# A change to a kernel

A Trainium2 kernel in Tile for eight cores. Each change is traced through the code before it is run; then its result is given, and at the end why.

## The inputs

From the reference program:

~~~python
D_MODEL = 1024
BATCH = 1
SEQ = 512
DEPTH = 2
MEM_LEN = 256
HEAD_DIM = 64
DA_HEADS = 4
DA_V_DIM = 2 * HEAD_DIM
GQ_HEADS = 8
GQ_KV_HEADS = 2
GQ_REP = GQ_HEADS // GQ_KV_HEADS
MX_HEADS = 4
MX_HEAD_DIM = 128
BRANCH_W = 512
N_BRANCHES = 3
GRID_W = 64
ROPE_THETA = 10000.0
Q_BLOCK = 128
NORM_EPS = 1e-6
N_GROUPS = 4
EXPERTS_PER_GROUP = 8
N_EXPERTS = N_GROUPS * EXPERTS_PER_GROUP
TOP_K = 2
D_EXPERT = 512
MOE_BLOCK = 128
IN_WIDTHS = (DA_HEADS * 2 * HEAD_DIM,
             DA_HEADS * 2 * HEAD_DIM,
             DA_HEADS * DA_V_DIM,
             GQ_HEADS * HEAD_DIM,
             GQ_KV_HEADS * HEAD_DIM,
             GQ_KV_HEADS * HEAD_DIM,
             MX_HEADS * MX_HEAD_DIM,
             N_BRANCHES * D_MODEL)
D_IN = sum(IN_WIDTHS)
kernel_name = 'hybrid_diffattn_axialgqa_memxattn_hiermoe'
F32 = jnp.float32
_drawn_inputs = setup_float32
def setup_float32(seed: int = 0) -> dict:
    key = jax.random.key(0)
    ks = jax.random.split(key, 32)
    def nrm(k, shape, scale):
        return jax.random.normal(k, shape, F32) * scale
    def gain(k, shape):
        return 1.0 + 0.02 * jax.random.normal(k, shape, F32)
    D = D_MODEL
    return {
        'x': nrm(ks[0], (BATCH, SEQ, D), 1.0),
        'mem': nrm(ks[1], (BATCH, MEM_LEN, D), 1.0),
        'mem_norm_g': gain(ks[2], (D,)),
        'w_mem_kv': nrm(ks[3], (D, 2 * MX_HEADS * MX_HEAD_DIM), D ** -0.5),
        'norm1_g': gain(ks[4], (DEPTH, D)),
        'w_in': nrm(ks[5], (DEPTH, D, D_IN), D ** -0.5),
        'lam_q1': nrm(ks[6], (DEPTH, HEAD_DIM), 0.1),
        'lam_k1': nrm(ks[7], (DEPTH, HEAD_DIM), 0.1),
        'lam_q2': nrm(ks[8], (DEPTH, HEAD_DIM), 0.1),
        'lam_k2': nrm(ks[9], (DEPTH, HEAD_DIM), 0.1),
        'subln_g': gain(ks[10], (DEPTH, DA_V_DIM)),
        'q_norm_g': gain(ks[11], (DEPTH, HEAD_DIM)),
        'k_norm_g': gain(ks[12], (DEPTH, HEAD_DIM)),
        'w_up_a': nrm(ks[13], (DEPTH, BRANCH_W, D), BRANCH_W ** -0.5),
        'w_up_b': nrm(ks[14], (DEPTH, BRANCH_W, D), BRANCH_W ** -0.5),
        'w_up_c': nrm(ks[15], (DEPTH, BRANCH_W, D), BRANCH_W ** -0.5),
        'w_out': nrm(ks[16], (DEPTH, D, D), D ** -0.5),
        'norm2_g': gain(ks[17], (DEPTH, D)),
        'w_router_group': nrm(ks[18], (DEPTH, D, N_GROUPS), D ** -0.5),
        'b_router_group': nrm(ks[19], (DEPTH, N_GROUPS), 0.01),
        'w_router_expert': nrm(ks[20], (DEPTH, D, N_EXPERTS), D ** -0.5),
        'b_router_expert': nrm(ks[21], (DEPTH, N_EXPERTS), 0.01),
        'w_exp_gate': nrm(ks[22], (DEPTH, N_EXPERTS, D, D_EXPERT), D ** -0.5),
        'w_exp_up': nrm(ks[23], (DEPTH, N_EXPERTS, D, D_EXPERT), D ** -0.5),
        'w_exp_down': nrm(ks[24], (DEPTH, N_EXPERTS, D_EXPERT, D), D_EXPERT ** -0.5),
        'final_norm_g': gain(ks[25], (D,)),
    }
def setup_float32(seed=0):
    import zlib
    import numpy as np
    out = dict(_drawn_inputs(seed))
    spreads = {}
    factors = {'mem_norm_g': 4.774,
     'q_norm_g': 5.048,
     'k_norm_g': 5.954,
     'b_router_group': 4.12,
     'b_router_expert': 3.202,
     'final_norm_g': 7.845,
     'lam_q2': 4.334,
     'subln_g': 2.837}
    for name, (base, spread) in spreads.items():
        noise = np.random.default_rng([zlib.crc32(name.encode()), seed]).standard_normal(out[name].shape)
        drawn = base * np.exp(spread * noise) if base else spread * noise
        out[name] = __import__('jax').numpy.asarray(drawn.astype(out[name].dtype))
    for name, factor in factors.items():
        out[name] = (out[name] * factor).astype(out[name].dtype)
    return out
def setup_inputs():
    return {k: jnp.asarray(v).astype(jnp.bfloat16) for k, v in setup_float32(0).items()}
~~~

## The kernel

This version passes the check below. Parts that the changes do not touch are left out, as marked.

~~~python
import math
import numpy as np
import concourse.bass as bass
import concourse.tile as tile
from concourse import mybir
F16 = mybir.dt.float16
BF = mybir.dt.bfloat16
F32 = mybir.dt.float32
I32 = mybir.dt.int32
AF = mybir.ActivationFunctionType
ALU = mybir.AluOpType
AX = mybir.AxisListType
ET = mybir.EngineType
RG = [list(range(8))]
EPS = 1e-6
ALL = (ET.Pool, ET.Activation, ET.PE, ET.DVE, ET.SP)
def input_shard_spec():
    return {"x": (None, ("core_a", "core_b", "hbm"), None)}
def _tables():
    tok = 4 * np.arange(128)[:, None] + np.arange(4)[None, :]
    inv1 = 10000.0 ** (-np.arange(0, 64, 2) / 64.0)
    a1 = tok[:, :, None] * inv1
    inv2 = 10000.0 ** (-np.arange(0, 32, 2) / 32.0)
    a2 = np.concatenate([(tok // 64)[:, :, None] * inv2, (tok % 64)[:, :, None] * inv2], -1)
    def blocks(a):
        c, s = np.cos(a), np.sin(a)
        return np.stack([np.concatenate([c, c], -1), np.concatenate([-s, s], -1)], 1)
    return np.ascontiguousarray(np.stack([blocks(a1), blocks(a2)])).astype(np.float16)
def kernel(tc, ins, outs):
    nc = tc.nc
    PE, V, A, G, SP = nc.tensor, nc.vector, nc.scalar, nc.gpsimd, nc.sync
    DEP = mybir.DependencyInfo(mybir.DependencyClass.Sync, mybir.DependencyReason.DATA)
    def after(a, b):
        tc.add_manual_dep(a.ins, b.ins.name, DEP, reason="gate")
# ... lines 35 to 66 left out
    small[:, 0:16] = np.tile(64.0 + 128.0 * np.arange(4), 4)[None, :]
    small[:, 16:21] = np.arange(5)
    d_small = nc.inline_tensor(small, "small")
    with (
        tc.sbuf_pool(name="cp", bufs=1) as cp,
        tc.sbuf_pool(name="wp", bufs=1) as wp,
        tc.sbuf_pool(name="sp", bufs=1) as sb,
# ... lines 74 to 76 left out
    ):
        def ps32(name="ps", shape=(128, 512)):
            return psp.tile(list(shape), F32, name=name, tag="ps")
        def ps16(name="pt", shape=(128, 1024)):
            return psp.tile(list(shape), F16, name=name, tag="ps")
        def S(shape, dt, name, tag=None):
            return sb.tile(shape, dt, name=name, tag=tag or name)
        recent = []
        def load(out, in_, gate=None, deep=3):
            m = SP.dma_start(out=out, in_=in_)
            if gate is not None:
                after(m, gate)
            if len(recent) >= deep:
                after(m, recent[-deep])
            recent.append(m)
            return m
        xb = S([64, 1024], BF, "xb", "mp")
        SP.dma_start(out=xb[:], in_=ins["x"][0])
        c_all = cp.tile([128, 768], F16, name="c_all")
        SP.dma_start(out=c_all[:], in_=d_cst[:, :])
        idn = c_all[:, 0:128]
        upp = c_all[:, 128:256]
        sel_r = c_all[:, 256:512].rearrange("p (t s) -> p t s", t=4)
        iota = c_all[:, 512:640]
        ones = c_all[:, 640:768]
        graw = cp.tile([42, 128], BF, name="graw")
        A.dma_start(out=graw[0:16, :], in_=ins["norm1_g"][:, :].rearrange("l (k p) -> (l k) p", p=128))
        A.dma_start(out=graw[16:32, :], in_=ins["norm2_g"][:, :].rearrange("l (k p) -> (l k) p", p=128))
        A.dma_start(out=graw[32:40, :], in_=ins["mem_norm_g"][:].rearrange("(k p) -> k p", p=128))
        A.dma_start(out=graw[40:42, :], in_=ins["subln_g"][:, :])
        w4 = wp.tile([128, 8, 512], BF, name="w4")
        wg = wp.tile([128, 8, 384], BF, name="wg")
        wup = wp.tile([128, 12, 128], BF, name="wup")
        wo = wp.tile([128, 1024], BF, name="wo")
        xg_ = wp.tile([128, 4, 8, 512], BF, name="w_eg")
        xu_ = wp.tile([128, 4, 8, 512], BF, name="w_eu")
        xd_ = wp.tile([128, 4, 4, 1024], BF, name="w_ed")
        def w_in(l):
            return ins["w_in"][l].rearrange("(k p) c -> p k c", p=128)
        def load_qkv(l, half=None, gate=None, deep=3):
            for kh in (range(2) if half is None else (half,)):
                for lo, n, off in ((0, 128, sp_q), (128, 64, sp_ka), (192, 64, sp_kb), (256, 64, sp_va), (320, 64, sp_vb)):
                    load(w4[:, 4 * kh:4 * kh + 4, lo:lo + n], w_in(l)[:, 4 * kh:4 * kh + 4, bass.ds(off, n)], gate, deep)
        def load_cq(l, gate=None):
            load(w4[:, :, 384:512], w_in(l)[:, :, bass.ds(sp_pair * 128 + 2304, 128)], gate)
        def load_gates(l, gate=None):
            v = ins["w_in"][l].rearrange("(k p) c -> p k c", p=128)
            for b in range(3):
                load(wg[:, :, 128 * b:128 * b + 128], v[:, :, bass.ds(sp_pid * 128 + 2816 + 1024 * b, 128)], gate)
        def load_mid(l, gate=None):
            for b, nm in enumerate(("w_up_a", "w_up_b", "w_up_c")):
                load(wup[:, 4 * b:4 * b + 4, :], ins[nm][l].rearrange("(f p) c -> p f c", p=128)[:, :, bass.ds(sp_pid * 128, 128)], gate)
            load(wo[:], ins["w_out"][l, bass.ds(sp_pid * 128, 128), :], gate)
        def expert_loads(l):
            for nms in (("w_exp_gate", "w_exp_up"), ("w_exp_down",)):
                for j in range(4):
                    for nm in nms:
                        dst = dict(w_exp_gate=xg_, w_exp_up=xu_, w_exp_down=xd_)[nm]
                        vw = ins[nm][l, bass.ds(sp_pid + 8 * j, 1)].rearrange("o (k p) c -> p (o k) c", p=128)
                        n = vw.shape[1] // 4
                        for h in range(4):
                            yield dst[:, j, n * h:n * h + n, :], vw[:, n * h:n * h + n, :]
        queues = [expert_loads(l) for l in range(2)]
        def load_exp(l, n, gate=None):
            for _ in range(n):
                nxt = next(queues[l], None)
                if nxt:
                    load(nxt[0], nxt[1], gate, 5)
        memb = xd_[:, 3, 0:2, :]
        wmk = xd_[:, 3, 2:4, :].rearrange("p a (b c) -> p (a b) c", c=256)
        tyt = cp.tile([128, 16], F32, name="tyt")
        tR = cp.tile([128, 2, 4, 64], F16, name="tR")
        gqk = cp.tile([128, 2, 2, 64], BF, name="gqk")
        SP.dma_start(out=gqk[:, :, 0], in_=ins["q_norm_g"][:, :].partition_broadcast(128))
        SP.dma_start(out=gqk[:, :, 1], in_=ins["k_norm_g"][:, :].partition_broadcast(128))
        load(memb, ins["mem"][0].rearrange("(t p) d -> p t d", p=128), None, 99)
        load_qkv(0, 0, None, 99)
        lamv = S([128, 4, 2, 64], BF, "lamv", "y16b")
        wr_raw = S([128, 2, 8, 36], BF, "wr_raw", "gy")
        brow = cp.tile([64, 2, 36], BF, name="brow")
        sml = cp.tile([128, 24], F32, name="sml")
        g2r = cp.tile([64, 1024], BF, name="g2r")
        def rest_loads(gate):
            after(SP.dma_start(out=tyt[:], in_=d_ty[bass.ds(sp_gqa, 1)].rearrange("o p c -> p (o c)")), gate)
            SP.dma_start(out=tR[:], in_=d_rope[bass.ds(sp_gqa, 1)].rearrange("o p s t e -> p (o s) t e"))
            load_cq(0, gate)
            wmv_ = ins["w_mem_kv"][:, :].rearrange("(k p) c -> p k c", p=128)
            load(wmk[:, :, 0:128], wmv_[:, :, bass.ds(sp_pair * 128, 128)], gate)
            load(wmk[:, :, 128:256], wmv_[:, :, bass.ds(sp_pair * 128 + 512, 128)], gate)
            load_gates(0)
            for i, nm in enumerate(("lam_q1", "lam_k1", "lam_q2", "lam_k2")):
                SP.dma_start(out=lamv[:, i], in_=ins[nm][:, :].partition_broadcast(128))
            load_mid(0)
            SP.dma_start(out=g2r[:], in_=ins["norm2_g"][0].partition_broadcast(64))
            load_exp(0, 12)
            for l in range(2):
                SP.dma_start(out=wr_raw[:, l, :, 0:4], in_=ins["w_router_group"][l].rearrange("(k p) c -> p k c", p=128))
                SP.dma_start(out=wr_raw[:, l, :, 4:36], in_=ins["w_router_expert"][l].rearrange("(k p) c -> p k c", p=128))
            SP.dma_start(out=brow[:, :, 0:4], in_=ins["b_router_group"][:, :].partition_broadcast(64))
            SP.dma_start(out=brow[:, :, 4:36], in_=ins["b_router_expert"][:, :].partition_broadcast(64))
            SP.dma_start(out=sml[:], in_=d_small[:, :])
        mhalf = cp.tile([128, 8], F32, name="mhalf")
        V.memset(mhalf[:], -0.5)
        junk = cp.tile([128, 8], F16, name="junk")
        A.activation(out=junk[:], in_=mhalf[:], func=AF.Square)
        x16f = cp.tile([128, 1024], F16, name="x16")
        V.memset(x16f[64:128, :], 0.0)
        x16 = x16f[0:64, :]
        V.tensor_copy(out=x16, in_=xb[:])
        gcol = cp.tile([128, 42], F32, name="gcol")
        def gains():
            ps = ps32("psg")
            PE.matmul(ps[:, 0:42], lhsT=graw[:], rhs=idn[0:42, 0:42], start=True, stop=True)
            V.tensor_copy(out=gcol[:], in_=ps[:, 0:42])
        def warm(n):
            ps = ps32("psw")
            for _ in range(n):
                PE.matmul(ps[:], lhsT=idn, rhs=c_all[:, 0:512], start=True, stop=True)
        def rstd_of(ss, n, cols, scale, nm):
            ms = S([n, cols], F32, "ms" + nm)
            V.tensor_scalar(out=ms[:], in0=ss, scalar1=scale, scalar2=EPS, op0=ALU.mult, op1=ALU.add)
            r = S([n, cols], F32, "rs" + nm)
            G.tensor_tensor(out=r[:], in0=ms[:], in1=mhalf[0:n, 0:cols], op=ALU.pow)
            return r
        def x_rstd(srcs, copy=False):
            ss = S([64, 2], F32, "ss")
            for h in range(2):
                sq = S([64, 512], F16, f"sq{h}", ("sqh", "ptm_")[h])
                if h and not copy:
                    V.scalar_tensor_tensor(out=sq[:], in0=srcs[h], scalar=1.0, in1=srcs[h], op0=ALU.mult, op1=ALU.mult, accum_out=ss[:, h:h + 1])
                    continue
                A.activation(out=sq[:], in_=srcs[h], func=AF.Square, accum_out=ss[:, h:h + 1])
            if copy:
                V.tensor_copy(out=x16[:, 0:512], in_=srcs[0])
            st = S([64, 1], F32, "st")
            V.tensor_scalar(out=st[:], in0=ss[:, 0:1], scalar1=1024.0 * EPS, scalar2=None, op0=ALU.add)
            ms = S([64, 1], F32, "msx")
            V.tensor_scalar(out=ms[:], in0=ss[:, 1:2], scalar1=st[:], scalar2=1.0 / 1024, op0=ALU.add, op1=ALU.mult)
            r = S([64, 1], F32, "rsx")
            G.tensor_tensor(out=r[:], in0=ms[:], in1=mhalf[0:64, 0:1], op=ALU.pow)
            if copy:
                V.tensor_copy(out=x16[:, 512:1024], in_=srcs[1])
            return r
        gsub, wr, mco = {}, {}, {}
        tB = cp.tile([128, 2, 4, 4, 64], F16, name="tB")
        def prep_rope(l):
            if l == 0:
                V.tensor_scalar(out=gqk[:], in0=gqk[:], scalar1=tyt[:, 0:1], scalar2=tyt[:, 1:2], op0=ALU.mult, op1=ALU.add)
            t = tB
            for b in range(4):
                gv = gqk[:, l, b // 2]
                V.tensor_tensor(out=t[:, 0, :, b], in0=tR[:, 0], in1=gv.unsqueeze(1).to_broadcast([128, 4, 64]), op=ALU.mult)
                for h in range(2):
                    V.tensor_tensor(out=t[:, 1, :, b, 32 * h:32 * h + 32], in0=tR[:, 1, :, 32 * h:32 * h + 32],
                                    in1=gv[:, 32 - 32 * h:64 - 32 * h].unsqueeze(1).to_broadcast([128, 4, 32]), op=ALU.mult)
        def prep_lam():
            lp = S([128, 2, 2, 64], F32, "lp", "dgm")
            for i in range(2):
                V.tensor_tensor(out=lp[:, i], in0=lamv[:, 2 * i], in1=lamv[:, 2 * i + 1], op=ALU.mult)
            ls = cp.tile([128, 2, 2], F32, name="ls")
            V.reduce_sum(out=ls[:], in_=lp[:], axis=AX.X)
            A.activation(out=ls[:], in_=ls[:], func=AF.Exp)
            for l in range(2):
                li = 0.8 - 0.6 * math.exp(-0.3 * l)
                t = cp.tile([128, 1], F32, name=f"nlam{l}")
                V.tensor_tensor(out=t[:], in0=ls[:, 1, l:l + 1], in1=ls[:, 0, l:l + 1], op=ALU.subtract)
                V.tensor_scalar(out=t[:], in0=t[:], scalar1=-li, scalar2=None, op0=ALU.add)
                m = cp.tile([128, 4], F32, name=f"mco{l}")
                V.scalar_tensor_tensor(out=m[:], in0=tyt[:, 10:14], scalar=t[:], in1=tyt[:, 6:10], op0=ALU.mult, op1=ALU.add)
                mco[l] = m
                g_ = cp.tile([128, 1], F32, name=f"gsub{l}")
                V.tensor_scalar(out=g_[:], in0=gcol[:, 40 + l:41 + l], scalar1=1.0 - li, scalar2=tyt[:, 1:2], op0=ALU.mult, op1=ALU.mult)
                V.tensor_tensor(out=g_[:], in0=g_[:], in1=tyt[:, 0:1], op=ALU.add)
                gsub[l] = g_
        bias = cp.tile([64, 2, 36], F32, name="bias")
        def prep_router():
            for l in range(2):
                w_ = cp.tile([128, 8, 36], F16, name=f"wr{l}")
                gl = gcol[:, 16 + 8 * l:24 + 8 * l]
                V.tensor_tensor(out=w_[:, :, 0:4], in0=wr_raw[:, l, :, 0:4], in1=gl.unsqueeze(2).to_broadcast([128, 8, 4]), op=ALU.mult)
                for j in range(4):
                    V.tensor_tensor(out=w_[:, :, 4:36].rearrange("p k (c j) -> p k c j", j=4)[:, :, :, j],
                                    in0=wr_raw[:, l, :, 4 + 8 * j:12 + 8 * j],
                                    in1=gl.unsqueeze(2).to_broadcast([128, 8, 8]), op=ALU.mult)
                wr[l] = w_
            V.tensor_copy(out=bias[:, :, 0:4], in_=brow[:, :, 0:4])
            for l in range(2):
                V.tensor_copy(out=bias[:, l, 4:36].rearrange("p (c j) -> p c j", j=4),
                              in_=brow[:, l, 4:36].rearrange("p (j c) -> p c j", j=4))
        v_sb = cp.tile([128, 4, 129], F16, name="v_sb")
        V.memset(v_sb[:, :, 128:129], 1.0)
        mv_sb = cp.tile([128, 2, 128], F16, name="mv_sb")
        mkT = cp.tile([128, 256], F16, name="mkT")
        cq_ = cp.tile([128, 2, 6], F32, name="cumq")
        V.memset(cq_[:], 0.0)
        mhz = cp.tile([128, 1], F32, name="mhz")
        V.memset(mhz[:], 0.0)
        zero = cp.tile([128, 1], F16, name="zero")
        V.memset(zero[:], 0.0)
        sqr = cp.tile([128, 2, 3, 65], BF, name="sqr")
        V.memset(sqr[:, :, :, 64:65], EPS)
        qz = cp.tile([128, 2, 512], F16, name="qz")
# ... lines 279 to 281 left out
        def h_send(l, get_r):
            dg = S([64, 64], F16, "dg")
            hT = [S([128, 8, 64, 4], F16, f"hT{h}", f"hx{h}") for h in range(2)]
            with tc.collective(replica_groups=RG, shared_outs=[hT[0][:], hT[1][:]], sems=2) as cc:
                r = get_r()
                V.tensor_scalar(out=dg[:], in0=idn[0:64, 0:64], scalar1=r[:], scalar2=None, op0=ALU.mult)
                for h in range(2):
                    ps = ps32("psh", (128, 4, 64))
                    for k in range(4):
                        PE.matmul(ps[:, k], lhsT=x16[:, 512 * h + 128 * k:512 * h + 128 * k + 128], rhs=dg[:], start=True, stop=True)
                    msg = S([128, 64, 4], F16, f"hmsg{h}", ("cqs", "om")[h])
                    m = V.tensor_tensor(out=msg[:], in0=ps[:].rearrange("p k t -> p t k"),
                                    in1=gcol[:, 8 * l + 4 * h:8 * l + 4 * h + 4].unsqueeze(1).to_broadcast([128, 64, 4]), op=ALU.mult)
                    cc.remote_dma_broadcast_einops(hT[h][:], msg[:], remote_sem=cc.sems[h], repeat="R p t k -> S p R t k")
                    if l == 0 and h == 1:
                        load_qkv(0, 1, m, 99)
                if l:
                    warm(5)
                else:
                    for _ in range(2):
                        mark["mT"] = next(mem_steps)
                for h in range(2):
                    cc.wait_inc(cc.sems[h], 16, acquire=[hT[h][:]])
            return [t[:].rearrange("p r (u t) k -> p t (r u) k", t=4) for t in hT]
        def mem_norm():
            ss = cp.tile([128, 2], F32, name="mss")
            sq = S([128, 1024], F16, "msq", "mp")
            A.activation(out=sq[:], in_=memb[:, 0], func=AF.Square, accum_out=ss[:, 0:1])
            sq = S([128, 1024], F16, "msq1", "t1")
            V.scalar_tensor_tensor(out=sq[:], in0=memb[:, 1], scalar=1.0, in1=memb[:, 1], op0=ALU.mult, op1=ALU.mult, accum_out=ss[:, 1:2])
            r = rstd_of(ss[:], 128, 2, 1.0 / 1024, "mem")
            yield
            dm = S([128, 2, 128], F16, "dm", "mn")
            for t in range(2):
                V.tensor_scalar(out=dm[:, t], in0=idn, scalar1=r[:, t:t + 1], scalar2=None, op0=ALU.mult)
            mT = S([128, 8, 256], F16, "mT", "y16a")
            for k2 in range(4):
                ps = ps32("psm", (128, 2, 256))
                for kk in range(2):
                    k = 2 * k2 + kk
                    for t in range(2):
                        m = PE.matmul(ps[:, kk, 128 * t:128 * t + 128], lhsT=memb[:, t, 128 * k:128 * k + 128],
                                  rhs=dm[:, t], start=True, stop=True)
                        mark.setdefault("memn", m)
                if k2 % 2:
                    V.tensor_tensor(out=mT[:, 2 * k2:2 * k2 + 2], in0=ps[:],
                                    in1=gcol[:, 32 + 2 * k2:34 + 2 * k2].unsqueeze(2).to_broadcast([128, 2, 256]), op=ALU.mult)
                else:
                    for kk in range(2):
                        A.activation(out=mT[:, 2 * k2 + kk], in_=ps[:, kk], func=AF.Copy, scale=gcol[:, 32 + 2 * k2 + kk:33 + 2 * k2 + kk])
            yield mT
        def mem_kv(mT):
            ps = ps32("psk")
            for k in range(8):
                PE.matmul(ps[:, 0:256], lhsT=wmk[:, k, 0:128], rhs=mT[:, k], start=(k == 0), stop=(k == 7))
            A.copy(out=mkT[:], in_=ps[:, 0:256])
            ps = ps32("psv")
            for t in range(2):
                for k in range(8):
                    PE.matmul(ps[:, 128 * t:128 * t + 128], lhsT=mT[:, k, 128 * t:128 * t + 128], rhs=wmk[:, k, 128:256],
                              start=(k == 0), stop=(k == 7))
            V.tensor_copy(out=mv_sb[:], in_=ps[:, 0:256].rearrange("p (t e) -> p t e", t=2))
        mem_steps = mem_norm()
        def attention(l, hT):
            oT = [S([128, 8, 256], F16, f"oT{b}", ("xa0", "xa1", "oT2")[b]) for b in range(3)]
            rp = [S([128, 2, 1024], F16, f"rq{h}") for h in range(2)]
            with tc.collective(replica_groups=RG, shared_outs=[t[:] for t in oT + rp], sems=5) as cc:
                pss = attend(l, hT, oT, rp, cc)
            return lambda: sum_finish(pss, rp, ((0, 1), (2, 3)))
        def attend(l, hT, oT, rp, cc):
            raw = S([128, 4, 4, 64], F16, "raw", "sel")
            t1 = S([128, 4, 4, 64], F16, "t1")
# ... lines 354 to 362 left out
            def proj_c(kh):
                for k in range(4):
                    PE.matmul(pc[:, 0:256], lhsT=w4[:, 4 * kh + k, 384:512], rhs=hT[kh][:, bass.ds(pe_hf * 2, 2), :, k],
                              start=(kh == 0 and k == 0), stop=(kh == 1 and k == 3))
            if l == 0:
                mT = mark["mT"]
                rest_loads(mark["memn"])
                prep_rope(0)
            for kh in range(2):
                if kh == 1:
                    if l == 0:
                        prep_lam()
                    pc = ps32("pc")
                    proj_c(0)
                    proj_c(1)
                    A.copy(out=qTm[:], in_=pc[:, 0:256])
                for j in range(4):
                    for k in range(4):
                        m = PE.matmul(pj[j][:, 0:384], lhsT=hT[kh][:, j, :, k], rhs=w4[:, 4 * kh + k, 0:384],
                                      start=(kh == 0 and k == 0), stop=(kh == 1 and k == 3))
                        if j == 0 and k == 0:
                            mark["proj", l, kh] = m
            def k_pow(j):
                G.tensor_tensor(out=rr[:, j, 2:3], in0=ssr[:, j, 2:3], in1=tyt[:, 2:3], op=ALU.pow)
            def q_pow(pr):
                G.tensor_tensor(out=rr[:, 2 * pr:2 * pr + 2, 0:2], in0=ssr[:, 2 * pr:2 * pr + 2, 0:2],
                                in1=tyt[:, 2:6].rearrange("p (a b) -> p a b", a=2), op=ALU.pow)
            def k_diag(j):
                V.tensor_scalar(out=dk[:, j], in0=idn, scalar1=rr[:, j, 2:3], scalar2=None, op0=ALU.mult)
            def q_diag(j):
                for i in range(2):
                    A.activation(out=dq[:, i, j], in_=idn, func=AF.Copy, scale=rr[:, j, i:i + 1])
            def ropes(j):
                V.tensor_tensor(out=t1[:, j], in0=raw[:, j], in1=tB[:, 0, j], op=ALU.mult)
                V.tensor_tensor(out=t2[:, j].rearrange("p b (h e) -> p b h e", h=2),
                                in0=raw[:, j].rearrange("p b (h e) -> p b h e", h=2)[:, :, ::-1, :],
                                in1=tB[:, 1, j].rearrange("p b (h e) -> p b h e", h=2), op=ALU.mult)
            def square(j):
                A.activation(out=sqr[:, j % 2, :, 0:64], in_=raw[:, j, 0:3], func=AF.Square, scale=0.125)
            for j in range(4):
                A.copy(out=raw[:, j], in_=pj[j][:, 0:256].rearrange("p (b e) -> p b e", b=4))
                if j:
                    square(j - 1)
                    V.reduce_sum(out=ssr[:, j - 1], in_=sqr[:, (j - 1) % 2], axis=AX.X)
                    k_pow(j - 1)
                    if j == 2:
                        q_pow(0)
                ropes(j)
                if j >= 2:
                    k_diag(j - 2)
            square(3)
            V.reduce_sum(out=ssr[:, 3], in_=sqr[:, 1], axis=AX.X)
            k_pow(3)
            q_pow(1)
            k_diag(2)
            for j in range(4):
                A.copy(out=v_sb[:, j, 0:128], in_=pj[j][:, 256:384])
                if j < 2:
                    q_diag(j)
            tg = S([128, 3, 512], F16, "tg")
            gps = {}
            def gates():
                for b in (2, 0, 1):
                    gps[0] = psq.tile([128, 512], F32, name="psgt", tag="gt")
                    for kh in range(2):
                        for k in range(4):
                            PE.matmul(gps[0][:], lhsT=wg[:, 4 * kh + k, 128 * b:128 * b + 128], rhs=hT[kh][:, :, :, k],
                                      start=(kh == 0 and k == 0), stop=(kh == 1 and k == 3))
                            if kh == 1 and k == 3:
                                A.activation(out=tg[:, b], in_=gps[0][:], func=AF.Tanh, scale=0.5)
                            yield
            gate_steps = gates()
            def fill(n):
                for _ in range(n):
                    next(gate_steps, None)
            om = S([128, 3, 256], F16, "om")
            def mem_scores():
                ps = ps32("pss")
                for q in range(2):
                    PE.matmul(ps[:, 256 * q:256 * q + 256], lhsT=qTm[:, 128 * q:128 * q + 128], rhs=mkT[:], start=True, stop=True)
                return ps
            def mem_max(ps):
                nm = S([128, 2], F32, "nmm")
                V.tensor_reduce(out=nm[:], in_=ps[:].rearrange("p (q m) -> p q m", q=2), axis=AX.X, op=ALU.max, negate=True)
                V.tensor_scalar(out=nm[:], in0=nm[:], scalar1=128.0 ** -0.5, scalar2=None, op0=ALU.mult)
                return nm
            pm_ = S([128, 2, 256], F16, "pm_", "ptm_")
            sm_ = S([128, 2], F32, "smm")
            def mem_exp(ps, nm):
                for q in range(2):
                    A.activation(out=pm_[:, q], in_=ps[:, 256 * q:256 * q + 256], func=AF.Exp, bias=nm[:, q:q + 1],
                                 scale=128.0 ** -0.5, accum_out=sm_[:, q:q + 1])
            def mem_scale():
                V.reciprocal(out=sm_[:], in_=sm_[:])
                G.tensor_tensor(out=pm_[:], in0=pm_[:], in1=sm_[:].unsqueeze(2).to_broadcast([128, 2, 256]), op=ALU.mult)
            pmT = S([128, 2, 256], F16, "pmT", "sqh")
            def mem_tr():
                px = ps16("pxm")
                for kt in range(2):
                    for q in range(2):
                        PE.transpose(px[:, 256 * kt + 128 * q:256 * kt + 128 * q + 128], pm_[:, q, 128 * kt:128 * kt + 128], idn)
                V.tensor_copy(out=pmT[:].rearrange("p a b -> p (a b)"), in_=px[:, 0:512])
            def mem_out():
                ps = ps32("pso")
                for kt in range(2):
                    PE.matmul(ps[:, 0:256], lhsT=mv_sb[:, kt], rhs=pmT[:, kt], start=(kt == 0), stop=(kt == 1))
                A.copy(out=om[:, 2], in_=ps[:, 0:256])
                cc.remote_dma_broadcast_einops(oT[2][:], om[:, 2], remote_sem=cc.sems[2], repeat="R p q -> S p R q")
            kT = S([128, 512], F16, "kT")
            def tr_q(pr):
                px = ps32("ptq")
                for q in range(2):
                    for i in range(2):
                        for n, t in enumerate((t1, t2)):
                            PE.matmul(px[64 * i:64 * i + 64, 128 * q:128 * q + 128], lhsT=t[:, 2 * pr + q, i], rhs=dq[:, i, 2 * pr + q],
                                      start=(n == 0), stop=(n == 1))
                if pr:
                    A.mul(out=qz[0:64, 0, 256 * pr:256 * pr + 256], in_=px[0:64, 0:256], mul=0.125)
                else:
                    V.tensor_scalar(out=qz[0:64, 0, 256 * pr:256 * pr + 256], in0=px[0:64, 0:256], scalar1=0.125, scalar2=None, op0=ALU.mult)
                A.mul(out=qz[64:128, 1, 256 * pr:256 * pr + 256], in_=px[64:128, 0:256], mul=0.125)
            def tr_k(pr):
                px = ps32("ptk")
                for q in range(2):
                    for i, t in enumerate((t1, t2)):
                        PE.matmul(px[:, 128 * q:128 * q + 128], lhsT=t[:, 2 * pr + q, 2:4].rearrange("p a e -> p (a e)"), rhs=dk[:, 2 * pr + q],
                                  start=(i == 0), stop=(i == 1))
                A.copy(out=kT[:, 256 * pr:256 * pr + 256], in_=px[:, 0:256])
            PT = [S([128, 2, 4, 256], F16, f"PT{h}", f"y16{'ab'[h]}") for h in range(2)]
            nm = S([128, 4, 2], F32, "nm")
            co = S([128, 4, 4], F32, "co")
            O = {}
            def score(hf, i):
                for j in (2 * hf, 2 * hf + 1):
                    ps = ps32("pss")
                    PE.matmul(ps[:], lhsT=qz[:, i, 128 * j:128 * j + 128], rhs=kT[:], start=True, stop=True)
                    n_ = nm[:, j, i:i + 1]
                    V.tensor_reduce(out=n_, in_=ps[:], axis=AX.X, op=ALU.max, negate=True)
                    if hf == 0 and i == 0:
                        A.activation(out=dq[:, i, j], in_=idn, func=AF.Copy, scale=n_)
                    else:
                        G.tensor_tensor(out=dq[:, i, j], in0=idn, in1=n_.to_broadcast([128, 128]), op=ALU.mult)
            def probs(hf, i):
                for kp in range(2):
                    ps = ps32("pst", (128, 2, 256))
                    for kk in range(2):
                        kt = 2 * kp + kk
                        PE.matmul(ps[:, kk], lhsT=kT[:, 128 * kt:128 * kt + 128], rhs=qz[:, i, 256 * hf:256 * hf + 256], start=True, stop=False)
                        PE.matmul(ps[:, kk], lhsT=ones, rhs=dq[:, i, 2 * hf:2 * hf + 2].rearrange("p j q -> p (j q)"), start=False, stop=True)
                    A.activation(out=PT[hf][:, i, 2 * kp:2 * kp + 2], in_=ps[:], func=AF.Exp)
# ... lines 513 to 516 left out
            def pv(hf, i):
                for jj in range(2):
                    j = 2 * hf + jj
                    if i == 0:
                        O[j] = ps32("pO")
                    for kt in range(4):
                        PE.matmul(O[j][:, 129 * i:129 * i + 129], lhsT=PT[hf][:, i, kt, 128 * jj:128 * jj + 128], rhs=v_sb[:, kt],
                                  start=(kt == 0), stop=(kt == 3))
            def fin(hf):
# ... lines 526 to 534 left out
                tm = S([128, 2, 2, 128], F32, "tm", "sel")
                for n, j in enumerate(js):
                    V.tensor_tensor(out=tm[:, n].rearrange("p i (s e) -> p i s e", s=2), in0=Os[n][:, :, 0:128].rearrange("p i (s e) -> p i s e", s=2),
                                    in1=cs[:, n].unsqueeze(3).to_broadcast([128, 2, 2, 64]), op=ALU.mult)
                jk = S([128, 128], F16, "jk", "cqs")
                for n, j in enumerate(js):
                    V.tensor_tensor(out=oa[:, j], in0=tm[:, n, 0], in1=tm[:, n, 1], op=ALU.add)
                    A.activation(out=jk[:], in_=oa[:, j], func=AF.Square, accum_out=ssa[:, j:j + 1])
                s_ = ssa[:, 2 * hf:2 * hf + 2]
                r_ = rsa[:, 2 * hf:2 * hf + 2]
                V.tensor_scalar(out=s_, in0=s_, scalar1=1.0 / 128, scalar2=EPS, op0=ALU.mult, op1=ALU.add)
                G.tensor_tensor(out=r_, in0=s_, in1=tyt[:, 14:15].to_broadcast([128, 2]), op=ALU.pow)
            def fin3(hf):
                V.tensor_scalar(out=ot[:, 2 * hf], in0=oa[:, 2 * hf], scalar1=rsa[:, 2 * hf:2 * hf + 1], scalar2=None, op0=ALU.mult)
                A.activation(out=ot[:, 2 * hf + 1], in_=oa[:, 2 * hf + 1], func=AF.Copy, scale=rsa[:, 2 * hf + 1:2 * hf + 2])
            def finish(pr):
                px = ps16("pto")
                for q in range(2):
                    PE.transpose(px[:, 128 * q:128 * q + 128], ot[:, 2 * pr + q], idn)
                V.tensor_scalar(out=om[:, pr], in0=px[:, 0:256], scalar1=gsub[l][:], scalar2=None, op0=ALU.mult)
                cc.remote_dma_broadcast_einops(oT[pr][:], om[:, pr], remote_sem=cc.sems[pr], repeat="R p q -> S p R q")
# ... lines 556 to 558 left out
            def up(pr, gy):
                ps = ps32("psu")
                for b in range(2):
                    for f in range(4):
                        m = PE.matmul(ps[:, 256 * b:256 * b + 256], lhsT=wup[:, 4 * b + f], rhs=oT[pr][:, 4 * b + f, :], start=(f == 0), stop=(f == 3))
                mark["up", l, pr] = m
                V.scalar_tensor_tensor(out=gy[:], in0=tg[:, 0:2, 256 * pr:256 * pr + 256], scalar=1.0,
                                       in1=ps[:].rearrange("p (b q) -> p b q", b=2), op0=ALU.add, op1=ALU.mult)
                V.tensor_tensor(out=gy[:, 0], in0=gy[:, 0], in1=gy[:, 1], op=ALU.add)
                V.tensor_tensor(out=mn[:, 256 * pr:256 * pr + 256], in0=gy[:, 0], in1=mp[:, 256 * pr:256 * pr + 256], op=ALU.add)
            def wout(pr):
                for t in range(2):
                    for h in range(2):
                        ps = ps32("psw_")
                        m = PE.matmul(ps[:], lhsT=mn[:, 256 * pr + 128 * t:256 * pr + 128 * t + 128], rhs=wo[:, 512 * h:512 * h + 512],
                                      start=True, stop=True)
                        o = ys[pr][:, t, 512 * h:512 * h + 512]
                        if h == 0:
                            V.tensor_scalar(out=o, in0=ps[:], scalar1=0.5, scalar2=None, op0=ALU.mult)
                        else:
                            A.mul(out=o, in_=ps[:], mul=0.5)
                mark["wout", l, pr] = m
                cc.remote_dma_broadcast_einops(rp[pr][:], ys[pr][:], remote_sem=cc.sems[3 + pr], rearrange="R (S u) t d -> S (R u) t d")
            if l == 0:
                mem_kv(mT)
            else:
                load_exp(1, 24, mark["proj", 1, 0])
            ps_m = mem_scores()
            fill(8)
            tr_k(0)
            tr_q(0)
            nm_m = mem_max(ps_m)
            k_diag(3)
            tr_k(1)
            q_diag(2)
            q_diag(3)
            score(0, 0)
            tr_q(1)
            mem_exp(ps_m, nm_m)
            score(0, 1)
            fill(2)
            score(1, 0)
            probs(0, 0)
            score(1, 1)
            mem_scale()
            probs(0, 1)
            pv(0, 0)
            probs(1, 0)
            pv(0, 1)
            mem_tr()
            probs(1, 1)
            fin(0)
            pv(1, 0)
            mem_out()
            fill(2)
            fin3(0)
            finish(0)
            pv(1, 1)
            fin(1)
            fill(6)
            fin3(1)
            finish(1)
            fill(6)
            if l == 0:
                prep_rope(1)
                prep_router()
            cc.wait_inc(cc.sems[2], 16, acquire=[oT[2][:]])
            ps = ps32("psu")
            for f in range(4):
                PE.matmul(ps[:], lhsT=wup[:, 8 + f], rhs=oT[2][:, 2 * f:2 * f + 2, :], start=(f == 0), stop=(f == 3))
            V.scalar_tensor_tensor(out=mp[:], in0=tg[:, 2], scalar=1.0, in1=ps[:], op0=ALU.add, op1=ALU.mult)
            gy = [S([128, 2, 256], F16, "gy"), S([128, 2, 256], F16, "gy1", "t2")]
# ... lines 631 to 641 left out
        def sum_start():
            pss = [ps32("psx") for h in range(2)]
            for h in range(2):
                PE.matmul(pss[h][0:64, :], lhsT=idn[:, 0:64], rhs=x16f[:, 512 * h:512 * h + 512], start=True, stop=False)
            return pss
        def sum_finish(pss, rp, pieces):
            for i, ts in enumerate(pieces):
                for h in range(2):
                    for t in ts:
                        mark["sum"] = PE.matmul(pss[h][0:64, :], lhsT=sel_r[:, t], rhs=rp[t // 2][:, t % 2, 512 * h:512 * h + 512],
                                  start=False, stop=(t == 3))
            out = [p[0:64, :] for p in pss]
            return x_rstd(out, copy=True)
        def reduce_into_x(produce, y, pieces):
            rp = [S([128, 2, 1024], F16, f"rp{h}", f"hx{h}") for h in range(2)]
            with tc.collective(replica_groups=RG, shared_outs=[rp[0][:], rp[1][:]], sems=len(pieces)) as cc:
                for i, ts in enumerate(pieces):
                    produce(ts)
                    cc.remote_dma_broadcast_einops(at(rp, ts), at(y, ts), remote_sem=cc.sems[i], rearrange="R (S u) t d -> S (R u) t d")
                pss = sum_start()
                for i, ts in enumerate(pieces):
                    cc.wait_inc(cc.sems[i], 16, acquire=[at(rp, ts)])
            return lambda: sum_finish(pss, rp, pieces)
        def moe(l, get_r):
# ... lines 666 to 738 left out
            def onehot(out, p, w):
                shp = [128, 4, p.shape[2], w]
                return V.tensor_tensor(out=out, in0=iota[:, 0:w].unsqueeze(1).unsqueeze(1).to_broadcast(shp),
                                       in1=p.unsqueeze(3).to_broadcast(shp), op=ALU.is_equal)
            def onehots():
                for i in range(2):
                    onehot(sel[:, :, i].rearrange("p t (c s) -> p t c s", c=2), pos[:, :, 2 * i:2 * i + 2], 64)
# ... lines 746 to 784 left out
            def gather(sl, xo):
                for kk in range(2):
                    ps = ps32("psga", (128, 4, 128))
                    for k in range(4):
                        for t in range(4):
                            m = PE.matmul(ps[:, k], lhsT=xa[kk][:, t, 128 * k:128 * k + 128], rhs=sl[:, t], start=(t == 0), stop=(t == 3))
                    (V.tensor_copy if kk else A.copy)(out=xo[:, 4 * kk:4 * kk + 4], in_=ps[:])
                return m
# ... lines 793 to 818 left out
            def item_tr(hT5, ho):
                px = ps16("pst5")
                for f in range(4):
                    PE.transpose(px[:, 128 * f:128 * f + 128], hT5[:, 128 * f:128 * f + 128], idn)
                A.copy(out=ho, in_=px[:, 0:512].rearrange("p (f s) -> p f s", f=4))
            def item_down(j, hi, yo, h):
                ps = ps32("psd5")
                for f in range(4):
                    PE.matmul(ps[:], lhsT=hi[:, f], rhs=xd_[:, bass.ds(j, 1), f, 512 * h:512 * h + 512].rearrange("p o c -> p (o c)"),
                              start=(f == 0), stop=(f == 3))
                A.copy(out=yo[:, 512 * h:512 * h + 512], in_=ps[:])
            def combine_tr(sw, co):
                px = ps16("psct")
                for t in range(4):
                    PE.transpose(px[:, 128 * t:128 * t + 128], sw[:, t], idn)
                A.copy(out=co, in_=px[:, 0:512])
# ... lines 835 to 869 left out
            for p_ in range(2):
                V.tensor_tensor(out=selw[:, :, p_].rearrange("p t (c s) -> p t c s", c=2),
                                    in0=sel[:, :, p_].rearrange("p t (c s) -> p t c s", c=2),
                                    in1=wc[:, :, 2 * p_:2 * p_ + 2].unsqueeze(3).to_broadcast([128, 4, 2, 64]), op=ALU.mult)
            mark["exp", l, 2] = gate_up(2)
            hi5 = S([128, 4, 128], BF, "hi5", "om")
            item_tr(ht5[:], hi5[:])
            mark["exp", l, 3] = gate_up(3)
            cmb = S([128, 3, 512], F16, "cmb", "t1")
            for p_ in (2, 0, 1):
                combine_tr(selw[:, :, p_], cmb[:, p_])
            ysl = S([128, 3, 1024], BF, "ysl", "oT2")
            for h in range(2):
                item_down(jr, hi5[:], ysl[:, 2], h)
                for p_ in range(2):
                    ps = ps32("psdn")
                    for f in range(4):
                        for jj in range(2):
                            m = PE.matmul(ps[64 * jj:64 * jj + 64, :], lhsT=hid[:, 2 * p_ + jj, f],
                                          rhs=xd_[:, 2 * p_ + jj, f, 512 * h:512 * h + 512], start=(f == 0), stop=(f == 3))
                    (V.tensor_copy if p_ else A.copy)(out=ysl[:, p_, 512 * h:512 * h + 512], in_=ps[:])
                mark["down", l, h] = m
            extras()
# ... lines 893 to 897 left out
            def produce(ts):
                for t in ts:
                    for h in range(2):
                        ps = ps32("pscb")
                        for p_ in (2, 0, 1):
                            PE.matmul(ps[:], lhsT=cmb[:, p_, 128 * t:128 * t + 128], rhs=ysl[:, p_, 512 * h:512 * h + 512],
                                      start=(p_ == 2), stop=(p_ == 1))
                        o = ys[t // 2][:, t % 2, 512 * h:512 * h + 512]
                        V.tensor_tensor(out=o, in0=o, in1=ps[:], op=ALU.add)
            return reduce_into_x(produce, ys, ((0, 1), (2,), (3,)))
        gains()
        hT = h_send(0, lambda: x_rstd([xb[:, 0:512], xb[:, 512:1024]]))
        for l in range(2):
            r = attention(l, hT)
            r = moe(l, r)
            if l == 0:
                load(g2r[:], ins["norm2_g"][1].partition_broadcast(64))
                hT = h_send(1, r)
        gfin = S([64, 1024], BF, "gfin", "t1")
        load(gfin[:], ins["final_norm_g"][:].partition_broadcast(64))
        xf = S([64, 1024], F16, "xf", "kT")
        ob = S([64, 1024], BF, "ob", "mp")
        oall = [S([128, 4, 512], BF, f"oall{h}", f"xa{h}") for h in range(2)]
        with tc.collective(replica_groups=RG, shared_outs=[oall[0][:], oall[1][:]], sems=2) as cc:
            r = r()
            for h in range(2):
                V.tensor_tensor(out=xf[:, 512 * h:512 * h + 512], in0=x16[:, 512 * h:512 * h + 512], in1=gfin[:, 512 * h:512 * h + 512], op=ALU.mult)
            for h in range(2):
                V.tensor_scalar(out=ob[:, 512 * h:512 * h + 512], in0=xf[:, 512 * h:512 * h + 512], scalar1=r[:], scalar2=None, op0=ALU.mult)
# ... lines 927 to 931 left out
        for h in range(2):
            SP.dma_start(out=ov[:, :, 512 * h:512 * h + 512], in_=oall[h][:])
~~~

## The check

Each version is built for the chip and then run in the instruction-level simulator with its race detector on. The run must end, and the outputs must be finite and agree with the reference within bounds. A version can fail by a data race, a semaphore race, a deadlock, NaN or inf, wrong values, a read of memory that it has not written, or a refusal by the build. The simulator fills memory that was never written with NaN and refuses most reads of bytes that still belong to an earlier tile. Tile gives a tile its slot at its first write; tiles of one tag take their slots in the order in which the code first writes them, while other ready work may be reordered; a deadlock over slots is found when the kernel is built.

## Change 1, to the kernel above

~~~diff
--- before.py
+++ after.py
@@ -99,11 +99,13 @@
         sel_r = c_all[:, 256:512].rearrange("p (t s) -> p t s", t=4)
         iota = c_all[:, 512:640]
         ones = c_all[:, 640:768]
-        graw = cp.tile([42, 128], BF, name="graw")
-        A.dma_start(out=graw[0:16, :], in_=ins["norm1_g"][:, :].rearrange("l (k p) -> (l k) p", p=128))
-        A.dma_start(out=graw[16:32, :], in_=ins["norm2_g"][:, :].rearrange("l (k p) -> (l k) p", p=128))
-        A.dma_start(out=graw[32:40, :], in_=ins["mem_norm_g"][:].rearrange("(k p) -> k p", p=128))
-        A.dma_start(out=graw[40:42, :], in_=ins["subln_g"][:, :])
+        mhalf = cp.tile([128, 8], F32, name="mhalf")
+        V.memset(mhalf[:], -0.5)
+        junk = cp.tile([128, 8], F16, name="junk")
+        A.activation(out=junk[:], in_=mhalf[:], func=AF.Square)
+        graw = [cp.tile([n, 128], BF, name=f"graw{i}") for i, n in enumerate((24, 18))]
+        A.dma_start(out=graw[0][0:16, :], in_=ins["norm1_g"][:, :].rearrange("l (k p) -> (l k) p", p=128))
+        A.dma_start(out=graw[0][16:24, :], in_=ins["mem_norm_g"][:].rearrange("(k p) -> k p", p=128))
         w4 = wp.tile([128, 8, 512], BF, name="w4")
         wg = wp.tile([128, 8, 384], BF, name="wg")
         wup = wp.tile([128, 12, 128], BF, name="wup")
@@ -157,6 +159,8 @@
         sml = cp.tile([128, 24], F32, name="sml")
         g2r = cp.tile([64, 1024], BF, name="g2r")
         def rest_loads(gate):
+            SP.dma_start(out=graw[1][0:16, :], in_=ins["norm2_g"][:, :].rearrange("l (k p) -> (l k) p", p=128))
+            SP.dma_start(out=graw[1][16:18, :], in_=ins["subln_g"][:, :])
             after(SP.dma_start(out=tyt[:], in_=d_ty[bass.ds(sp_gqa, 1)].rearrange("o p c -> p (o c)")), gate)
             SP.dma_start(out=tR[:], in_=d_rope[bass.ds(sp_gqa, 1)].rearrange("o p s t e -> p (o s) t e"))
             load_cq(0, gate)
@@ -175,19 +179,15 @@
             SP.dma_start(out=brow[:, :, 0:4], in_=ins["b_router_group"][:, :].partition_broadcast(64))
             SP.dma_start(out=brow[:, :, 4:36], in_=ins["b_router_expert"][:, :].partition_broadcast(64))
             SP.dma_start(out=sml[:], in_=d_small[:, :])
-        mhalf = cp.tile([128, 8], F32, name="mhalf")
-        V.memset(mhalf[:], -0.5)
-        junk = cp.tile([128, 8], F16, name="junk")
-        A.activation(out=junk[:], in_=mhalf[:], func=AF.Square)
         x16f = cp.tile([128, 1024], F16, name="x16")
         V.memset(x16f[64:128, :], 0.0)
         x16 = x16f[0:64, :]
-        V.tensor_copy(out=x16, in_=xb[:])
         gcol = cp.tile([128, 42], F32, name="gcol")
-        def gains():
+        def gains(i):
+            n = (24, 18)[i]
             ps = ps32("psg")
-            PE.matmul(ps[:, 0:42], lhsT=graw[:], rhs=idn[0:42, 0:42], start=True, stop=True)
-            V.tensor_copy(out=gcol[:], in_=ps[:, 0:42])
+            PE.matmul(ps[:, 0:n], lhsT=graw[i][:], rhs=idn[0:n, 0:n], start=True, stop=True)
+            V.tensor_copy(out=gcol[:, 24 * i:24 * i + n], in_=ps[:, 0:n])
         def warm(n):
             ps = ps32("psw")
             for _ in range(n):
@@ -210,6 +210,9 @@
                 V.tensor_copy(out=x16[:, 0:512], in_=srcs[0])
             st = S([64, 1], F32, "st")
             V.tensor_scalar(out=st[:], in0=ss[:, 0:1], scalar1=1024.0 * EPS, scalar2=None, op0=ALU.add)
+            if not copy:
+                gains(0)
+                V.tensor_copy(out=x16, in_=xb[:])
             ms = S([64, 1], F32, "msx")
             V.tensor_scalar(out=ms[:], in0=ss[:, 1:2], scalar1=st[:], scalar2=1.0 / 1024, op0=ALU.add, op1=ALU.mult)
             r = S([64, 1], F32, "rsx")
@@ -252,7 +255,7 @@
         def prep_router():
             for l in range(2):
                 w_ = cp.tile([128, 8, 36], F16, name=f"wr{l}")
-                gl = gcol[:, 16 + 8 * l:24 + 8 * l]
+                gl = gcol[:, 24 + 8 * l:32 + 8 * l]
                 V.tensor_tensor(out=w_[:, :, 0:4], in0=wr_raw[:, l, :, 0:4], in1=gl.unsqueeze(2).to_broadcast([128, 8, 4]), op=ALU.mult)
                 for j in range(4):
                     V.tensor_tensor(out=w_[:, :, 4:36].rearrange("p k (c j) -> p k c j", j=4)[:, :, :, j],
@@ -325,22 +328,25 @@
                         mark.setdefault("memn", m)
                 if k2 % 2:
                     V.tensor_tensor(out=mT[:, 2 * k2:2 * k2 + 2], in0=ps[:],
-                                    in1=gcol[:, 32 + 2 * k2:34 + 2 * k2].unsqueeze(2).to_broadcast([128, 2, 256]), op=ALU.mult)
+                                    in1=gcol[:, 16 + 2 * k2:18 + 2 * k2].unsqueeze(2).to_broadcast([128, 2, 256]), op=ALU.mult)
                 else:
                     for kk in range(2):
-                        A.activation(out=mT[:, 2 * k2 + kk], in_=ps[:, kk], func=AF.Copy, scale=gcol[:, 32 + 2 * k2 + kk:33 + 2 * k2 + kk])
+                        A.activation(out=mT[:, 2 * k2 + kk], in_=ps[:, kk], func=AF.Copy, scale=gcol[:, 16 + 2 * k2 + kk:17 + 2 * k2 + kk])
             yield mT
         def mem_kv(mT):
             ps = ps32("psk")
             for k in range(8):
                 PE.matmul(ps[:, 0:256], lhsT=wmk[:, k, 0:128], rhs=mT[:, k], start=(k == 0), stop=(k == 7))
-            A.copy(out=mkT[:], in_=ps[:, 0:256])
+            ps_k = ps
             ps = ps32("psv")
             for t in range(2):
                 for k in range(8):
                     PE.matmul(ps[:, 128 * t:128 * t + 128], lhsT=mT[:, k, 128 * t:128 * t + 128], rhs=wmk[:, k, 128:256],
                               start=(k == 0), stop=(k == 7))
+            yield
+            A.copy(out=mkT[:], in_=ps_k[:, 0:256])
             V.tensor_copy(out=mv_sb[:], in_=ps[:, 0:256].rearrange("p (t e) -> p t e", t=2))
+            yield
         mem_steps = mem_norm()
         def attention(l, hT):
             oT = [S([128, 8, 256], F16, f"oT{b}", ("xa0", "xa1", "oT2")[b]) for b in range(3)]
@@ -370,8 +376,6 @@
                 prep_rope(0)
             for kh in range(2):
                 if kh == 1:
-                    if l == 0:
-                        prep_lam()
                     pc = ps32("pc")
                     proj_c(0)
                     proj_c(1)
@@ -397,6 +401,9 @@
                 V.tensor_tensor(out=t2[:, j].rearrange("p b (h e) -> p b h e", h=2),
                                 in0=raw[:, j].rearrange("p b (h e) -> p b h e", h=2)[:, :, ::-1, :],
                                 in1=tB[:, 1, j].rearrange("p b (h e) -> p b h e", h=2), op=ALU.mult)
+            if l == 0:
+                kv_steps = mem_kv(mT)
+                next(kv_steps)
             def square(j):
                 A.activation(out=sqr[:, j % 2, :, 0:64], in_=raw[:, j, 0:3], func=AF.Square, scale=0.125)
             for j in range(4):
@@ -412,6 +419,8 @@
                     k_diag(j - 2)
             square(3)
             V.reduce_sum(out=ssr[:, 3], in_=sqr[:, 1], axis=AX.X)
+            if l == 0:
+                next(kv_steps)
             k_pow(3)
             q_pow(1)
             k_diag(2)
@@ -579,17 +588,16 @@
                             A.mul(out=o, in_=ps[:], mul=0.5)
                 mark["wout", l, pr] = m
                 cc.remote_dma_broadcast_einops(rp[pr][:], ys[pr][:], remote_sem=cc.sems[3 + pr], rearrange="R (S u) t d -> S (R u) t d")
-            if l == 0:
-                mem_kv(mT)
-            else:
+            if l:
                 load_exp(1, 24, mark["proj", 1, 0])
-            ps_m = mem_scores()
-            fill(8)
+            if l:
+                fill(8)
             tr_k(0)
             tr_q(0)
-            nm_m = mem_max(ps_m)
+            ps_m = mem_scores()
             k_diag(3)
             tr_k(1)
+            nm_m = mem_max(ps_m)
             q_diag(2)
             q_diag(3)
             score(0, 0)
@@ -600,6 +608,9 @@
             score(1, 0)
             probs(0, 0)
             score(1, 1)
+            if l == 0:
+                gains(1)
+                prep_lam()
             mem_scale()
             probs(0, 1)
             pv(0, 0)
@@ -618,7 +629,7 @@
             fill(6)
             fin3(1)
             finish(1)
-            fill(6)
+            fill(24)
             if l == 0:
                 prep_rope(1)
                 prep_router()
@@ -905,7 +916,6 @@
                         o = ys[t // 2][:, t % 2, 512 * h:512 * h + 512]
                         V.tensor_tensor(out=o, in0=o, in1=ps[:], op=ALU.add)
             return reduce_into_x(produce, ys, ((0, 1), (2,), (3,)))
-        gains()
         hT = h_send(0, lambda: x_rstd([xb[:, 0:512], xb[:, 512:1024]]))
         for l in range(2):
             r = attention(l, hT)
~~~

### Trace

**Step 1. The hunks.**
- a: `mhalf`/`junk` move up. `graw` becomes two tiles, [24,128] (norm1, mem_norm) and [18,128].
- b: `rest_loads` fills `graw[1]` on SP with norm2 and subln.
- c: `gains(i)` writes `gcol[:, 24*i:24*i+n]` through a "ps" bank. The early `x16` copy is removed.
- d: `x_rstd` with `copy` false calls `gains(0)` and copies `xb` into `x16`.
- e: `prep_router` reads gcol 24+8l.
- f: `mem_norm` reads gcol 16 to 23. `mem_kv` becomes a generator holding banks psk and psv.
- g: `prep_lam` leaves the projection. `mem_kv` is stepped inside the rope phase.
- h: `fill(8)` only for l = 1. `mem_scores` and `mem_max` move down.
- i: `gains(1)` and `prep_lam` go after `score(1, 1)`.
- j: `fill(6)` becomes `fill(24)`. The global `gains()` goes.

**Step 2. The column map of gcol.** Tile 0 has rows 0-15 for norm1 (l times k, 2x8) and rows 16-23 for mem_norm, so n = 24 and gcol 0-23. Tile 1 has rows 0-15 for norm2 and 16-17 for subln, so n = 18 and gcol 24-41.

Readers: `h_send` uses `8*l+4*h`, at most 15. `mem_norm` with k2 = 0 reads columns 16 and 17, k2 = 1 reads 16+2 to 18+2, and k2 = 3 reads 22 to 24 exclusive. `prep_router` takes 24-31 for l = 0 and 32-39 for l = 1. `prep_lam` still reads `40 + l`, which is subln row 16+l of tile 1. All printed readers agree. Whether an unseen MoE line reads gcol cannot be told.

**Step 3. Are the new matmul operands legal?** `lhsT=graw[i][:]` is [n,128] and `rhs=idn[0:n, 0:n]`, both from partition 0, giving 128 x n fp32 in one bank with `start=True`. The copy out is on VectorE, which may read PSUM. Every row of each tile has a DMA: 16+8 = 24 and 16+2 = 18. No unwritten row enters the contraction.

**Step 4. Is gcol written before its first reads?** `h_send(0)` calls `r = get_r()`, which runs `gains(0)`, ahead of the `hmsg` multiply and ahead of `next(mem_steps)`. Columns 24-41 come from `gains(1)`, directly before `prep_lam`; `prep_router` comes later still. `graw[1]` is loaded by `rest_loads`, called at the top of `attend(0)`. The reads follow the writes in code order, so Tile places the waits.

**Step 5. The moved `x16` copy and the slot "mp".** `xb` has tag "mp", and `msq` takes the same slot at its first write in `mem_norm`. Could `msq` arrive while `xb` is still to be read? The reads of `xb` are the two squares and `V.tensor_copy(out=x16, in_=xb[:])`, all inside `get_r()`. The first `next(mem_steps)` comes after the send loop, so `msq` waits for them. The first reader of `x16` is the `psh` matmul, also after `get_r()`. In later calls `copy=True` keeps this block out, so `xb` is not touched again.

**Step 6. `mhalf` moved.** Its memset on VectorE precedes `junk` and the pow on GpSimd. ScalarE now has `junk` ahead of the gain DMAs; it needs only the memset, so nothing waits in a circle.

**Step 7. PSUM slots with `mem_kv` stepped.** At `next(kv_steps)` the four `pj` banks are live; their v columns are read only by the later `A.copy(out=v_sb...)`. `pc` ends with `A.copy(out=qTm...)`, issued earlier. With psk and psv six banks are held, seven if `pc` is slow. The pool sizes are in left-out lines; eight banks exist and the "gt" tile takes at least one.

Could psv wait on something behind it? With six or more slots only `pc` need be released, and its copy stands earlier on ScalarE than the copy of psk. The psk matmuls need `wmk`, `mT` and no bank freed later. No cycle with six or seven slots.

**Step 8. Is the generator drained enough?** The first `next` emits both matmul groups. The second, after `V.reduce_sum(out=ssr[:, 3]...)`, emits `mkT` and `mv_sb`. Both are under `if l == 0`, where `mT` is assigned. `mkT` is read in `mem_scores`, now after `tr_q(0)`, and `mv_sb` in `mem_out`. Both writes come first. psk and psv are separate tiles, kept by `ps_k`.

The two psv groups share one bank in sequence on disjoint columns. t = 0 finishes its accumulation before t = 1 starts; clearing the bits, as the Trainium skill's PSUM page describes, leaves the finished data alone.

**Step 9. Slots "y16a" and "y16b".** `mT` shares "y16a" with `PT[0]`, first written in `probs(0, 0)`, after `mem_kv`. `lamv` shares "y16b" with `PT[1]`. `prep_lam` now runs after `score(1, 1)`: is `PT[1]` written by then? The calls in order are `probs(0, 0)`, `score(1, 1)`, `prep_lam`, `probs(0, 1)`, `pv(0, 0)`, `probs(1, 0)`. Of these, only `probs(1, 0)` writes `PT[1]`. The last read of `lamv` precedes it, so `PT[1]` waits for the old tile rather than overtaking it.

`lp` has tag "dgm"; its other users lie in left-out lines, and no guess is made.

**Step 10. Are `mco` and `gsub` present when read?** `gsub[l]` is read in `finish(0)`, after `prep_lam`. `fin(0)` also comes after it, so an `mco[l]` there finds its key. A read in a body executed at definition time between the old and new places would fail, such as lines 513 to 516; the four names `oa`, `ot`, `ssa`, `rsa` need definitions around there. The printed lines show no early read.

**Step 11. Gate steps.** The generator has 3x8 = 24 steps. At l = 0: 2+2+6 = 10, then `fill(24)` runs the remaining 14 and stops through `next(..., None)`. At l = 1: 8+2+2+6 = 18, then 6 remain. The Tanh of each b is emitted before the eighth yield, so `tg[:, 2]` (step 8) and `tg[:, 0:2]` (step 24) precede `mp` and `up`. The next "gt" tile comes after the previous Tanh. `hT` is read later than before, but its "hx" slots are next taken by `rp` in the MoE reduction.

**Step 12. Moved `mem_scores`.** Its bank is held until `mem_exp`, which still follows `tr_q(1)`. `mem_max` on VectorE now follows `tr_k(1)`, and `nm_m` exists before `mem_exp(ps_m, nm_m)`. The hold is shorter than before.

`gains(1)` adds one short-lived bank, released by a VectorE copy that waits for its matmul, which reads what the `graw[1]` DMAs load. Those SP transfers stand first in `rest_loads` and carry no gate, so they cannot wait on attention.

**Step 13. Expert storage and semaphores.** `wmk` and `memb` lie in `xd_[:, 3]`. `load_exp(0, 12)` reaches only gate and up pieces (the first 32 items), and `mem_kv` now reads earlier, never later. The `cc.sems` indices and the wait counts of 16 are unchanged.

**Step 14. Weighing.** No printed line yields a fault. The riskiest new access is the late read of `lamv`, closed by `prep_lam()` standing before `probs(1, 0)`. Residual risk lies in the hidden pool size and the "dgm" tag. The forecast is a pass.

Verdict before the run: it passes the check (chance of passing: 84 in 100).

### Result

The version passed the check.

## Why change 1 passed

A near version read memory that it had not written, or went out of bounds:

~~~text
concourse.bass_interp.WorkerFailure: Worker process crashed during simulation: 1 (exit code 1), 2 (exit code 1), 3 (exit code 1), 6 (exit code 1), 7 (exit code 1), 8 (exit code 1)
Worker 1 raised RuntimeError: Attempt to read data for sbuf tensor tg_436 (id: 69) accessed memory that's partially uninitialized
(The other workers' errors are in this exception's `raised`, and on stderr.)
~~~

From that version to this one:

~~~diff
--- before.py
+++ after.py
@@ -630,5 +630,5 @@
             fin3(1)
             finish(1)
-            fill(6)
+            fill(24)
             if l == 0:
                 prep_rope(1)
~~~

The easiest place to break is the gate generator. `for b in (2, 0, 1)` with 2 x 4 matmuls per branch yields 24 times, and each branch's `Tanh` into `tg[:, b]` runs just before the eighth yield of its group: steps 8, 16 and 24. Nothing but `fill` advances it.

Change 1 puts `fill(8)` under `if l:`, so at l = 0 the calls before the last one give 2 + 2 + 6 = 10. With the near version's `fill(6)` the total is 16. That covers branches 2 and 0, and `tg[:, 1]` is never written. `up` then reads `tg[:, 0:2, ...]`, half of it unwritten. The message names `tg` as "partially uninitialized", which fits. It does not print the reading instruction, so `up` at l = 0 is the likely reader.

`fill(24)` runs the 14 missing steps and stops through `next(gate_steps, None)`. At l = 1 the earlier calls give 18 and it runs the last 6. The passing kernel was protected by an unconditional `fill(8)`: 8 + 2 + 2 + 6 + 6 = 24. That a generator's body runs only as far as it is stepped is Python's rule; the step counts come from the code.

On a chip. No chip run of this version is shown, and a pass in the simulator leaves that open.

The trace in hindsight. The forecast was right, and step 11 decided it: 24 steps, 10 run before the last call at l = 0 and 18 at l = 1, with all three `Tanh` writes emitted before `mp` and `up`. The near version, which by the same count stops at 16, failed on `tg`, which agrees with that count. Step 7 rested on an unprinted pool size, step 9 left the other "dgm" users open, and step 10 left open early reads of `mco` and `gsub` in unprinted lines, as step 2 did for unseen `gcol` readers. The pass settles these for the checker: the build found no slot cycle, no missing key was met and no wrong value appeared.

To carry over. When a call that steps a generator becomes conditional, recount the steps on each branch against the generator's yields, and check that the last write inside it is emitted before its first reader.
